# A change to a kernel

A Trainium2 kernel in Tile. Each change is traced through the code before it is run; then its result is given, and at the end why.

## The inputs

From the reference program:

~~~python
D_MODEL = 1024
BATCH = 1
SEQ = 512
DEPTH = 2
N_EVEN = (DEPTH + 1) // 2
N_ODD = DEPTH // 2
NORM_EPS = 1e-6
ROPE_THETA = 10000.0
NEG_INF = -1e30
DN_HEADS = 4
DN_HEAD_DIM = 128
DN_WIDTH = DN_HEADS * DN_HEAD_DIM
DN_CONV = 3
DN_CHUNK = 64
DN_COLS = 4 * DN_WIDTH + 4 * DN_HEADS
DIL_HEADS = 8
DIL_HEAD_DIM = 64
DIL_WIDTH = DIL_HEADS * DIL_HEAD_DIM
DIL_PATTERNS = ((128, 1), (512, 4), (2048, 16))
AB_IN = DN_COLS + 3 * DIL_WIDTH
AB_OUT = DN_WIDTH + DIL_WIDTH
RET_HEADS = 4
RET_KEY_DIM = 64
RET_VAL_DIM = 128
RET_QK = RET_HEADS * RET_KEY_DIM
RET_V = RET_HEADS * RET_VAL_DIM
RET_CHUNK = 64
RET_COLS = 2 * RET_QK + 2 * RET_V
HY_WIDTH = 512
HY_SHORT = 3
HY_EMB = 33
HY_ORDER = 64
HY_TARGET = 1e-2
HY_FAST = 0.3
HY_SLOW = 1.5
CD_IN = RET_COLS + 3 * HY_WIDTH
CD_OUT = RET_V + HY_WIDTH
D_FF = 2816
FFN_CONV = 3
kernel_name = 'bidir_hybrid_deltanet_dilated_retention_hyena'
f32 = jnp.float32
~~~

The reference program's inputs, by name, type and shape:

~~~text
x: float32 [1, 512, 1024]
norm_mix: float32 [2, 1024]
norm_ffn: float32 [2, 1024]
final_norm: float32 [1024]
ab_w_in: float32 [1, 1024, 3600]
dn_conv_w: float32 [1, 3, 1536]
dn_a_log: float32 [1, 2, 4]
dn_dt_bias: float32 [1, 2, 4]
dn_norm_w: float32 [1, 128]
ab_w_out: float32 [1, 1024, 1024]
cd_w_in: float32 [1, 1024, 3072]
ret_log_decay: float32 [1, 2, 4]
hy_conv_w: float32 [1, 3, 1536]
hy_conv_b: float32 [1, 1536]
hy_w1: float32 [1, 33, 64]
hy_b1: float32 [1, 64]
hy_f1: float32 [1, 64]
hy_w2: float32 [1, 64, 64]
hy_b2: float32 [1, 64]
hy_f2: float32 [1, 64]
hy_w3: float32 [1, 64, 1024]
hy_bias: float32 [1, 512]
cd_w_out: float32 [1, 1024, 1024]
ffn_w_in: float32 [2, 1024, 5632]
ffn_conv_w: float32 [2, 3, 2816]
ffn_conv_b: float32 [2, 2816]
ffn_w_out: float32 [2, 2816, 1024]
~~~

## The kernel

This version passes the check below. Parts that the changes do not touch are left out, as marked.

~~~python
import math
from contextlib import ExitStack
import numpy as np
import concourse.bass as bass
import concourse.tile as tile
from concourse import mybir
F32 = mybir.dt.float32
F32R = mybir.dt.float32r
AF = mybir.ActivationFunctionType
ALU = mybir.AluOpType
AX = mybir.AxisListType
PSUM = bass.MemoryType.PSUM
S = 512
D = 1024
DFF = 2816
NT = 4
# ... lines 17 to 19 left out
def host_constants():
# ... lines 21 to 39 left out
    cs = np.cos(th).astype(f32)
# ... lines 41 to 44 left out
    wf = np.full((128, 4), 2.0 / 1024, f32)
    wf[0, 0] = 1.0 / 1024
# ... lines 47 to 53 left out
    st = np.arange(511, dtype=f32) / f32(511)
    d0, d1 = f32(math.log(1e-2) / 1.5), f32(math.log(1e-2) / 0.3)
    dl = np.abs(np.concatenate([d0 * (f32(1) - st) + d1 * st, [d1]]).astype(f32))
    c["decay"] = np.exp((-tl[:, None] * dl[None, :]).astype(f32).astype(np.float64)).astype(f32)
    return c
def bc(ap, shape):
    return ap.to_broadcast(shape)
# ... lines 61 to 71 stand in the diff
            self.ss[t] = k.sm.tile([128, 4], F32, tag="ss", name="ss", bufs=8)
        jk = k.sm.tile([128, 512], F32, tag="jk", name="jk", bufs=1)
        k.nc.scalar.activation(jk, k.x[:, t, half * 512:half * 512 + 512], AF.Square, scale=1.0 / 32,
                               accum_out=self.ss[t][:, half:half + 1])
    def scale(self, t):
        k, ss = self.k, self.ss[t]
        nc = k.nc
        self.square(t, 1)
        nc.gpsimd.tensor_scalar(ss[:, 2:3], ss[:, 0:1], ss[:, 1:2], EPS, op0=ALU.add, op1=ALU.add)
        nc.gpsimd.tensor_tensor(ss[:, 3:4], ss[:, 2:3], k.mhalf[:, 0:1], op=ALU.pow)
        xn = k.xp.tile([128, D], F32, tag="xn", name="xn")
# ... lines 83 to 88 stand in the diff
        if self.h is None:
            self.h = [[k.big.tile([128, 4, S], F32R, tag="h", name=f"h{n}{g}") for g in range(2)] for n in "hl"]
        xn = self.xn[t]
        for g in range(2):
            pt = k.wk((128, 4, 128), "nt")
            for j in range(4):
                kk = 4 * g + j
                k.nc.tensor.transpose(pt[:, j, :], xn[:, kk * 128:kk * 128 + 128], k.ident)
            sl = slice(t * 128, t * 128 + 128)
            k.split(self.h[0][g][:, :, sl], self.h[1][g][:, :, sl], pt)
    def ht(self, k, sl=slice(0, S)):
        return [v[k // 4][:, k % 4, sl] for v in self.h]
class K:
    def __init__(self, ctx, tc, I):
        self.tc, self.nc, self.I = tc, tc.nc, I
        nc = self.nc
        pool = lambda n, b, **kw: ctx.enter_context(tc.tile_pool(name=n, bufs=b, **kw))
        self.cst = pool("cst", 1)
        self.big = pool("big", 4)
        self.wp = pool("wp", 2)
        self.yp = pool("yp", 4)
# ... lines 110 to 124 stand in the diff
        return self.ps.tile(list(shape), F32, tag="wk", name=nm)
    def split(self, hi, lo, src):
        self.nc.scalar.copy(hi, src)
        self.nc.vector.tensor_sub(lo, src, hi)
    def want_cols(self, w, c0, n=128):
        self.queue.append((w[:, c0:c0 + n].rearrange("(k p) c -> p k c", p=128), [128, KT, n]))
    def want_rows(self, w, r0, nk, c0=0):
        self.queue.append((w[r0:r0 + nk * 128, c0:c0 + 512].rearrange("(k p) c -> p k c", p=128), [128, nk, 512]))
    def fetch(self):
        src, shape = self.queue.pop(0)
        raw = self.wp.tile(shape, F32, tag="raw", name="raw", bufs=3)
# ... lines 136 to 142 stand in the diff
            self.fetch()
        return self.ready.pop(0)
    def mm3(self, out, a, b, start, stop):
        mm = self.nc.tensor.matmul
        mm(out, a[0], b[0], start=start, stop=False)
        mm(out, a[0], b[1], start=False, stop=False)
        mm(out, a[1], b[0], start=False, stop=stop)
    def proj_t(self, w, n, out, sl=slice(0, S)):
        for k in range(KT):
            self.mm3(out, (w[0][:, k, :], w[1][:, k, :]), n.ht(k, sl), k == 0, k == KT - 1)
    def first(self, n, left, cols):
        ws, accs = [], []
# ... lines 155 to 157 left out
        for half in range(2):
# ... lines 159 to 164 left out
    def proj_tok(self, n, out_fn, filler=None):
        accs = [self.acc(nm=f"pt{t}") for t in range(NT)]
        for c in range(4):
            w = self.get()
            for t in range(NT):
                for j in range(2):
                    kk = 2 * c + j
# ... lines 172 to 205 stand in the diff
                self.want_rows(w, r0 + j * 128, 2, half * 512)
    def conv3(self, out, ps, w, o, b=None):
        nc = self.nc
        w0, w1, w2 = [w[:, k:k + 1] for k in o]
        if b is None:
# ... lines 211 to 228 left out
    def rstd(self, ss, scale, eps, out):
        nc = self.nc
        t = self.sm.tile(list(ss.shape), F32, tag="rst", name="rst")
        nc.gpsimd.tensor_scalar(t, ss, scale, eps, op0=ALU.mult, op1=ALU.add)
        nc.gpsimd.tensor_tensor(out, t, self.mhalf[:, :ss.shape[1]], op=ALU.pow)
    def y_tiles(self):
        return [[self.yp.tile([128, 2, S], F32R, tag="y", name=f"y{n}{a}") for a in range(2)] for n in "hl"]
# ... lines 236 to 241 stand in the diff
            for f in range(g0, g1):
                self.want_cols(win, f * 128)
                self.want_cols(win, DFF + f * 128)
            self.want_out(wout, g0 * 128, g1 - g0)
    def ffn(self, l, norm, left, nxt):
        nc = self.nc
        NF = DFF // 128
        with ExitStack() as ctx:
            fp = ctx.enter_context(self.tc.tile_pool(name=f"ffn{l}", bufs=1))
            cw = self.ffn_cw[l]
            for g0, g1 in ((0, 12), (12, 22)):
                gh, gl = [], []
                for f in range(g0, g1):
# ... lines 255 to 262 left out
                    sl = fp.tile([128, S], F32, tag="sl", name="sl", bufs=2)
                    nc.scalar.activation(sl, c, AF.Silu)
                    nc.vector.tensor_mul(sl, up, sl)
                    hi = fp.tile([128, S], F32R, tag="ghi", name="ghi", bufs=12)
                    lo = fp.tile([128, S], F32R, tag="glo", name="glo", bufs=12)
# ... lines 268 to 274 stand in the diff
        self.ffn_cw = [self.rows_t(self.cst, [I["ffn_conv_w"][l].rearrange("k (f p) -> (k f) p", p=128),
                                              I["ffn_conv_b"][l].rearrange("(f p) -> f p", p=128)], f"ffncw{l}") for l in range(2)]
    def load_rope(self, pool):
        rope = pool.tile([128, 2, S], F32, name="rope")
        self.nc.sync.dma_start(rope, self.I["rope"])
        return rope
    def rope_split(self, pool, rope, ps, tag, bufs, scale=1.0):
# ... lines 282 to 290 left out
        hi = pool.tile([128, S], F32R, tag=tag + "h", name=tag + "h", bufs=bufs)
        lo = pool.tile([128, S], F32R, tag=tag + "l", name=tag + "l", bufs=bufs)
        self.split(hi, lo, t)
        return hi, lo
    def want_dilated(self):
# ... lines 296 to 301 left out
                for k in range(4):
                    self.want_rows(w, k * 256, 2, B0 + 1024)
# ... lines 304 to 310 stand in the diff
            dp = ctx.enter_context(self.tc.tile_pool(name="dil", bufs=1))
            rope = self.load_rope(dp)
# ... lines 313 to 323 left out
                st = self.sm.tile([128, 6], F32, tag="st", name="st", bufs=8)
# ... lines 325 to 336 left out
            def turn(p, i):
                for e in range(2):
                    tp = self.wk((128, 4, 128), "tp")
                    for j in range(4):
                        nc.tensor.transpose(tp[:, j, :], sm[p, i, e][:, j * 128:j * 128 + 128], self.ident)
                    t = dp.tile([128, 4, 128], F32, tag="pT", name="pT", bufs=4)
                    (V.tensor_copy if e else nc.scalar.copy)(t, tp)
                    pT[p, i, e] = t
# ... lines 345 to 361 left out
            for u in range(len(units) + 3):
                if u < len(units):
                    scores(*units[u])
                if 0 <= u - 2 < len(units):
                    turn(*units[u - 2])
                if 0 <= u - 3:
# ... lines 368 to 374 stand in the diff
        for which in (1, 0, 2):
            for h in range(4):
# ... lines 377 to 392 stand in the diff
            nc.tensor.transpose(bt[:, c, :], bs[:, c * 128:(c + 1) * 128], self.ident[:16, :16])
        T = lambda nm, sh=(128, 4, 8): dp.tile(list(sh), F32, name=nm)
# ... lines 395 to 402 left out
        V.tensor_scalar(e, e, 1.0, None, op0=ALU.add)
# ... lines 404 to 406 left out
        V.tensor_tensor(u, u, y, op=ALU.min)
        nc.scalar.activation(e, u, AF.Exp)
        nc.scalar.activation(row[:, 1, :], row[:, 1, :], AF.Exp)
        V.tensor_scalar(u, e, 1.0, None, op0=ALU.add)
        nc.scalar.activation(g, u, AF.Ln)
        V.tensor_scalar(u, u, -1.0, None, op0=ALU.add)
        V.tensor_scalar(g2, u, 0.0, None, op0=ALU.is_equal)
        V.tensor_tensor(u, u, g2, op=ALU.add)
        V.reciprocal(u, u)
        V.tensor_tensor(g2, g2, e, op=ALU.mult)
        V.tensor_tensor(e, e, u, op=ALU.mult)
        V.tensor_tensor(g, g, e, op=ALU.mult)
        V.tensor_tensor(g, g, g2, op=ALU.add)
        V.tensor_scalar(y, y, 0.0, None, op0=ALU.max)
        V.tensor_tensor(g, g, y, op=ALU.add)
# ... lines 422 to 431 left out
        self.eG = [eg[:, 32 * d:32 * d + 16].rearrange("p (c h) -> p c h", c=4) for d in range(2)]
        self.eR = [eg[:, 32 * d + 16:32 * d + 32].rearrange("p (c h) -> p c h", c=4) for d in range(2)]
        self.eT = eg[:, 64:96].rearrange("p (c d) -> p c d", c=4)
        self.neG = T("neG", (128, 2, 4, 4))
# ... lines 436 to 451 stand in the diff
            if which == 2:
                nc.scalar.copy(V_[:, :, h, :], tp)
                return
            ss = self.sm.tile([128, 4], F32, tag="dss", name="dss", bufs=2)
            for cc in range(4):
                jk = self.sm.tile([128, 128], F32, tag="jk2", name="jk2", bufs=1)
                nc.scalar.activation(jk, tp[:, cc, :], AF.Square, accum_out=ss[:, cc:cc + 1])
            r = self.sm.tile([128, 4, 1], F32, tag="dr", name="dr", bufs=2)
            self.rstd(ss, 1.0, 1e-6, r[:, :, 0])
# ... lines 461 to 539 stand in the diff
                        s_ = P[d][r, 4 * c:4 * c + 4, r]
                        if d == 0:
# ... lines 542 to 628 stand in the diff
                if st:
                    for d, c in enumerate(cs):
# ... lines 631 to 646 stand in the diff
                for d, c in enumerate(cs):
# ... lines 648 to 655 stand in the diff
                        for h in range(4):
# ... lines 657 to 663 stand in the diff
                            nc.tensor.matmul(sp[d][:, h, :], kd[:, h, :], vn[d][:, h, :], start=True, stop=True)
                        for h in range(4):
                            if st:
# ... lines 667 to 698 stand in the diff
            for s in range(2):
                self.want_cols(w, which * 256 + s * 128)
# ... lines 701 to 703 left out
    def retention(self, n, left):
        nc, I = self.nc, self.I
        V = nc.vector
        with ExitStack() as ctx:
            rp = ctx.enter_context(self.tc.tile_pool(name="ret", bufs=1))
# ... lines 709 to 732 left out
            def scores(h):
                q, k = qk[0, h // 2], qk[1, h // 2]
                r = slice(64 * (h % 2), 64 * (h % 2) + 64)
                for j in range(4):
                    sp = self.wk(nm="rsp")
                    self.mm3(sp, [a[r, j * 128:(j + 1) * 128] for a in k], [a[r, :] for a in q], True, True)
                    t = rp.tile([128, S], F32, tag=f"sd{j}", name=f"sd{j}", bufs=2)
                    o = 384 - 128 * j
# ... lines 741 to 747 stand in the diff
                    scores(h + 1)
                for i in range(4):
                    for j in range(4):
                        nc.tensor.matmul(O[i][:, h, :], sd[h, j][:, i * 128:(i + 1) * 128], v[:, j, h * 128:(h + 1) * 128], start=(j == 0), stop=(j == 3))
            Os = []
            for t in range(4):
# ... lines 754 to 763 stand in the diff
    def sin_layer(self, hp, o, ps, b, f):
        nc = self.nc
        V = nc.vector
        a = self.g2(hp, "sa")[:64]
        n = self.g2(hp, "sn")[:64]
        V.tensor_scalar(a, ps, b, f, op0=ALU.add, op1=ALU.mult)
# ... lines 770 to 773 left out
        c2 = math.floor((2 * math.pi - c1) * 2 ** 20) / 2 ** 20
# ... lines 775 to 780 left out
        nc, I = self.nc, self.I
        h2 = hp.tile([64, S], F32, name="h2")
        ws = hp.tile([64, 2, 512], F32, name="ws")
# ... lines 784 to 792 left out
        for i, nm in enumerate(("hy_b1", "hy_f1", "hy_b2", "hy_f2")):
# ... lines 794 to 796 left out
        ps = self.wk((64, S), "hm")
# ... lines 798 to 801 left out
        ps = self.wk((64, S), "hm")
# ... lines 803 to 810 left out
    def hyena(self, n):
        nc, I = self.nc, self.I
        V = nc.vector
        with ExitStack() as ctx:
            hp = ctx.enter_context(self.tc.tile_pool(name="hy", bufs=1))
# ... lines 816 to 819 left out
            wf = hp.tile([128, 4], F32, name="wf")
# ... lines 821 to 826 left out
            def turn(ct):
                tp = self.wk((128, 4, 128), "tp")
                for t in range(4):
                    nc.tensor.transpose(tp[:, t, :], u[:, ct, t * 128:(t + 1) * 128], self.ident)
                for a in range(2):
                    self.split(uh[a][:, :, ct * 128:(ct + 1) * 128], ul[a][:, :, ct * 128:(ct + 1) * 128], tp[:, 2 * a:2 * a + 2, :])
# ... lines 833 to 837 left out
                    v.append(tile_("tab", F32R))
                self.split(tab[i][0][k], tab[i][1][k], raw)
            for ct in range(4):
                for which in (2, 1, 0):
# ... lines 842 to 849 left out
                    elif which == 0:
                        turn(pend)
                        pend = None
                if ct == 0:
                    next(mlp)
                elif ct == 1:
                    hid, ws3 = next(mlp)
                else:
# ... lines 858 to 867 stand in the diff
                    ps = self.wk(nm="fp")
# ... lines 869 to 872 left out
                    self.split(hs[0][:, t, :], hs[1][:, t, :], dc)
                return [[x[:, t, :] for t in range(4)] for x in hs]
            H = []
            Hn = hp.tile([128, 512], F32, name="Hn")
# ... lines 877 to 890 stand in the diff
                    V.memset(Hi[0:1, 0, :], 0.0)
# ... lines 892 to 899 stand in the diff
                V.tensor_mul(b, vp, H[1][:, ft, :])
                nc.gpsimd.tensor_sub(a, a, b)
                c, d = self.xp.tile([128, S], F32, tag="xn", name="zc"), self.xp.tile([128, S], F32, tag="xn", name="zd")
                V.tensor_mul(c, vp, hb)
# ... lines 904 to 915 left out
            for ct in range(4):
                ps = self.acc(nm="yp")
                c = slice(ct * 128, ct * 128 + 128)
                for i, Zx in enumerate(Z):
                    for ft in range(4):
                        self.mm3(ps, [z[:, ft, c] for z in Zx], [tb[ft] for tb in tab[i]], i + ft == 0, i + ft == 4)
                t = self.xp.tile([128, S], F32, tag="xn", name="yt")
# ... lines 923 to 929 stand in the diff
    I, nc = k.I, k.nc
# ... lines 931 to 936 left out
    k.want_out(I["cd_w_out"][0], 0, 4)
# ... lines 938 to 962 stand in the diff
_INS = ['x', 'norm_mix', 'norm_ffn', 'final_norm', 'ab_w_in', 'dn_conv_w', 'dn_a_log', 'dn_dt_bias',
# ... lines 964 to 970 left out
    arrays, I = {}, {}
# ... lines 972 to 975 left out
        I[n] = nc.dram_tensor(f"in_{n}_dram", a.shape, mybir.dt.from_np(a.dtype), kind="ExternalInput").ap()
# ... lines 977 to 982 left out
~~~

## The check

Each version is built for the chip and then run in the instruction-level simulator with its race detector on. The run must end, and the outputs must be finite and agree with the reference within bounds. A version can fail by a data race, a semaphore race, a deadlock, NaN or inf, wrong values, a read of memory that it has not written, or a refusal by the build. The simulator fills memory that was never written with NaN and refuses most reads of bytes that still belong to an earlier tile. Tile gives a tile its slot at its first write; tiles of one tag take their slots in the order in which the code first writes them, while other ready work may be reordered; a deadlock over slots is found when the kernel is built.

## Change 1, to the kernel above

~~~diff
--- before.py
+++ after.py
@@ -61,11 +61,11 @@
 class Norm:
     out = None
     def __init__(self, k, src):
-        self.k = k
-        nc = k.nc
-        self.w = k.cst.tile([128, D], F32, tag="nrow", name="nrow")
-        nc.sync.dma_start(self.w, bc(src, [128, D]))
+        self.k, self.src = k, src
         self.ss, self.xn, self.h = {}, {}, None
+    def load(self):
+        self.w = self.k.cst.tile([128, D], F32, tag="nrow", name="nrow")
+        self.k.nc.sync.dma_start(self.w, bc(self.src, [128, D]))
     def square(self, t, half):
         k = self.k
         if half == 0:
@@ -83,6 +83,8 @@
         for h in range(2):
             sl = slice(h * 512, h * 512 + 512)
             nc.vector.scalar_tensor_tensor(xn[:, sl], k.x[:, t, sl], ss[:, 3:4], self.w[:, sl], op0=ALU.mult, op1=ALU.mult)
+            if self.out is not None:
+                nc.sync.dma_start(self.out[t * 128:t * 128 + 128, sl], xn[:, sl])
         self.xn[t] = xn
     def turn(self, t):
         k = self.k
@@ -110,15 +112,15 @@
         self.xp = pool("xp", 2)
         self.sm = pool("sm", 4)
         self.ps = pool("ps", 4, space=PSUM)
-        self.x = self.cst.tile([128, NT, D], F32, name="x")
         self.ident = self.cst.tile([128, 128], F32, name="ident")
         self.mhalf = self.cst.tile([128, 4], F32, name="mhalf")
         nc.sync.dma_start(self.ident, I["ident"])
         nc.vector.memset(self.mhalf, -0.5)
-        self.queue, self.ready = [], []
-    def load_x(self, x):
-        for t in range(NT):
-            self.nc.sync.dma_start(self.x[:, t, :], x[0, t * 128:(t + 1) * 128, :])
+        self.queue, self.ready, self.pool_lo = [], [], False
+    def new_x(self, nm="x"):
+        return self.cst.tile([128, NT, D], F32, tag="x", name=nm)
+    def load_x(self, t):
+        self.nc.sync.dma_start(self.x[:, t, :], self.I["x"][0, t * 128:(t + 1) * 128, :])
     def acc(self, shape=(128, 512), nm="acc"):
         return self.ps.tile(list(shape), F32, tag="acc", name=nm)
     def wk(self, shape=(128, 512), nm="wk"):
@@ -136,7 +138,8 @@
         self.nc.sync.dma_start(raw, src)
         hi = self.wp.tile(shape, F32R, tag="whi", name="whi", bufs=WB)
         lo = self.wp.tile(shape, F32R, tag="wlo", name="wlo", bufs=WB)
-        self.split(hi, lo, raw)
+        self.nc.scalar.copy(hi, raw)
+        (self.nc.gpsimd if self.pool_lo else self.nc.vector).tensor_tensor(lo, raw, hi, op=ALU.subtract)
         self.ready.append((hi, lo))
     def get(self):
         while self.queue and len(self.ready) < 2:
@@ -172,34 +175,47 @@
                     self.mm3(accs[t], n.ht(kk, slice(t * 128, t * 128 + 128)), (w[0][:, j, :], w[1][:, j, :]), kk == 0, kk == KT - 1)
         for t in range(NT):
             out_fn(t, accs[t])
+    def out_unit(self, ws, y, t, half, nxt=None, acc=None, k0=0, start=True):
+        if acc is None:
+            acc = self.acc(nm="oacc")
+        n = 2 * len(ws)
+        for j in range(n):
+            self.mm3(acc, y(k0 + j, t), [v[:, j % 2, :] for v in ws[j // 2]], start and j == 0, j == n - 1)
+        xs = self.x[:, t, half * 512:half * 512 + 512]
+        self.nc.vector.tensor_add(xs, acc, xs)
+        if nxt:
+            if half:
+                nxt.scale(t)
+            else:
+                nxt.square(t, 0)
+    def out_proj4(self, y, nxt=None, order=(0, 1, 2, 3), before={}):
+        if nxt:
+            nxt.load()
+        ws = [self.get() for _ in range(4)]
+        for i, t in enumerate(order):
+            before.get(i, lambda: None)()
+            for half in range(2):
+                self.out_unit(ws[2 * half:2 * half + 2], y, t, half, nxt)
+            if nxt and i and nxt.out is None:
+                nxt.turn(order[i - 1])
+        return [order[-1]]
     def out_proj(self, y, nk, nxt=None):
-        nc = self.nc
+        if nxt:
+            nxt.load()
         for half in range(2):
             accs = [self.acc(nm=f"oacc{t}") for t in range(NT)]
-            done = 0
-            while done < nk:
-                n = min(4, nk - done)
-                ws = [self.get() for _ in range(n // 2)]
-                last = done + n == nk
+            n = nk - 8 if half else nk - 2
+            for k0 in range(0, n, 2):
+                w = self.get()
                 for t in range(NT):
-                    for j in range(n):
-                        kk = done + j
-                        a = [v[kk][:, t * 128:t * 128 + 128] for v in y]
-                        self.mm3(accs[t], a, [v[:, j % 2, :] for v in ws[j // 2]], kk == 0, kk == nk - 1)
-                    if last:
-                        xs = self.x[:, t, half * 512:half * 512 + 512]
-                        nc.vector.tensor_add(xs, accs[t], xs)
-                        if nxt and half:
-                            nxt.scale(t)
-                            if nxt.out is not None:
-                                nc.sync.dma_start(nxt.out[t * 128:t * 128 + 128, :], nxt.xn[t])
-                            elif t >= 2:
-                                nxt.turn(t - 2)
-                done += n
-            if nxt and not half:
-                for t in range(NT):
-                    nxt.square(t, 0)
-        return [2, 3]
+                    for j in range(2):
+                        self.mm3(accs[t], y(k0 + j, t), [v[:, j, :] for v in w], k0 + j == 0, False)
+            ws = [self.get() for _ in range((nk - n) // 2)]
+            for t in range(NT):
+                self.out_unit(ws, y, t, half, nxt, accs[t], n, False)
+                if nxt and half and t and nxt.out is None:
+                    nxt.turn(t - 1)
+        return [3]
     def want_out(self, w, r0, nk):
         for half in range(2):
             for j in range(0, nk, 2):
@@ -236,6 +252,9 @@
     @staticmethod
     def y_list(yh, yl):
         return [[v[p // 2][:, p % 2, :] for p in range(4)] for v in (yh, yl)]
+    @staticmethod
+    def by_tile(y):
+        return lambda k, t: [v[k][:, t * 128:t * 128 + 128] for v in y]
     def want_ffn(self, l):
         win, wout = self.I["ffn_w_in"][l], self.I["ffn_w_out"][l]
         for g0, g1 in ((0, 12), (12, 22)):
@@ -268,7 +287,7 @@
                     self.split(hi, lo, sl)
                     gh.append(hi)
                     gl.append(lo)
-                r = self.out_proj((gh, gl), g1 - g0, nxt if g1 == NF else None)
+                r = self.out_proj(self.by_tile((gh, gl)), g1 - g0, nxt if g1 == NF else None)
         return r
     def load_ffn_consts(self):
         I = self.I
@@ -304,7 +323,7 @@
         for p in range(2, 4):
             self.want_cols(w, B0 + p * 128)
             self.want_cols(w, B0 + 512 + p * 128)
-    def dilated(self, n, left):
+    def dilated(self, n, left, tail):
         nc, I = self.nc, self.I
         V = nc.vector
         with ExitStack() as ctx:
@@ -368,7 +387,9 @@
                     pv(*units[u - 3])
                 if later and u in (0, 1, 4, 5):
                     project(*later.pop(0))
-            return self.y_list(yh, yl)
+                if tail and u >= 16:
+                    tail.pop(0)()
+            return self.by_tile(self.y_list(yh, yl))
     def want_delta(self):
         w = self.I["ab_w_in"][0]
         self.want_cols(w, 2048, 16)
@@ -377,16 +398,20 @@
                 self.want_cols(w, which * 512 + h * 128)
         for k in range(4):
             self.want_rows(w, k * 256, 2, 1536)
-    def w2(self, dp, nm, shape=(128, 4, 128)):
-        return dp.tile(list(shape), F32, tag="w2", name=nm, bufs=9)
+    def s2(self, nm):
+        n = len(self.scr)
+        self.scri = (self.scri + 1) % n
+        return self.scr[self.scri]
+    def s2h(self, nm):
+        return self.s2(nm).rearrange("p (a b) -> p a b", a=4)
+    def delta_first(self, n):
+        self.bap = self.acc((16, S), "bap")
+        self.proj_t(self.get(), n, self.bap)
     def gates(self, dp, n):
         nc, I = self.nc, self.I
         V = nc.vector
-        ba = self.get()
-        bp = self.acc((16, S), "bap")
-        self.proj_t(ba, n, bp)
-        bs = self.w2(dp, "bas", (128, S))[:16]
-        V.tensor_copy(bs, bp)
+        bs = self.s2("bas")[:16]
+        V.tensor_copy(bs, self.bap)
         yield
         bt = self.wk((128, 4, 16), "bat")
         for c in range(4):
@@ -436,16 +461,15 @@
         for d in range(2):
             V.tensor_scalar(self.neG[:, d], self.eG[d], -1.0, None, op0=ALU.mult)
         self.beta, self.g = beta, g
-    def delta_prep(self, dp, n):
+    def delta_prep(self, dp, n, K_, Q_, V_, Z_):
         nc, I = self.nc, self.I
         V = nc.vector
         cw = self.rows_t(dp, [I["dn_conv_w"][0].rearrange("k (f p) -> (k f) p", p=128)], "dncw")
-        Q_, K_, V_ = [dp.tile([128, 4, 4, 128], F32, name=x) for x in ("qtok", "ktok", "vtok")]
-        Z_ = dp.tile([128, 4, 512], F32, name="ztok")
         gates = self.gates(dp, n)
         next(gates)
-        pend = None
-        def turn(sl, which, h):
+        pend = []
+        def turn():
+            sl, which, h = pend.pop(0)
             tp = self.wk((128, 4, 128), "tp")
             for cc in range(4):
                 nc.tensor.transpose(tp[:, cc, :], sl[:, cc * 128:(cc + 1) * 128], self.ident)
@@ -461,79 +485,92 @@
             if which == 0:
                 nc.gpsimd.tensor_scalar(r, r, 128 ** -0.5, None, op0=ALU.mult)
             V.tensor_tensor((Q_, K_)[which][:, :, h, :], tp, bc(r, [128, 4, 128]), op=ALU.mult)
-        for i, (which, h) in enumerate([(w_, h_) for w_ in (1, 0, 2) for h_ in range(4)]):
+        def tile(which, h):
             f = which * 4 + h
             ap = self.acc(nm="ap")
             self.proj_t(self.get(), n, ap)
-            c = self.w2(dp, "c", (128, S))
+            c = self.s2("c")
             self.conv3(c, ap, cw, (f, 12 + f, 24 + f))
-            sl = self.w2(dp, "sl", (128, S))
-            nc.scalar.activation(sl, c, AF.Silu)
-            if pend:
-                turn(*pend)
-            pend = (sl, which, h)
-            if i in (1, 11):
+            nc.scalar.activation(c, c, AF.Silu)
+            pend.append((c, which, h))
+        for i, (which, h) in enumerate([(w_, h_) for w_ in (1, 0) for h_ in range(4)]):
+            tile(which, h)
+            if i:
+                turn()
+            if i in (1, 7):
                 next(gates, None)
-        zs = []
+        tile(2, 0)
+        turn()
+        yield
+        for h in range(1, 4):
+            tile(2, h)
+            turn()
+            yield
+        turn()
+        yield
         self.proj_tok(n, lambda t, a: nc.scalar.activation(Z_[:, t, :], a, AF.Silu))
-        turn(*pend)
         for t in range(4):
             zv = Z_[:, t, :].rearrange("p (h e) -> p h e", h=4)
             nc.gpsimd.tensor_tensor(zv, zv, bc(self.dnw[:, None, :], [128, 4, 128]), op=ALU.mult)
-        return Q_, K_, V_, Z_
-    def deltanet(self, n, mid=None):
+        yield
+    def deltanet(self, n, yb, nxt):
         nc, I = self.nc, self.I
         V = nc.vector
         with ExitStack() as ctx:
             dp = ctx.enter_context(self.tc.tile_pool(name="dn", bufs=1))
+            scr = self.new_x("scr").rearrange("p a (b c) -> p (a b) c", b=2)
+            self.scr, self.scri = [scr[:, i] for i in range(6)], 0
             self.tri = dp.tile([128, 5, 128], F32, name="tri")
             nc.sync.dma_start(self.tri, I["tri"])
             self.ones = dp.tile([128, 128], F32, name="ones")
             nc.vector.memset(self.ones, 1.0)
             self.dnw = dp.tile([128, 128], F32, name="dnw")
             nc.sync.dma_start(self.dnw, bc(I["dn_norm_w"], [128, 128]))
-            mraw = self.w2(dp, "mraw", (128, 256)).rearrange("p (a b) -> p a b", a=2)
+            mraw = self.s2("mraw")[:, :256].rearrange("p (a b) -> p a b", a=2)
             nc.sync.dma_start(mraw, I["maskneg"])
             mneg = dp.tile([128, 2, 128], F32R, name="mneg")
             V.tensor_copy(mneg, mraw)
             identr = dp.tile([128, 128], F32R, name="identr")
             V.tensor_copy(identr, self.ident)
-            Qt, Kt, Vt, Zt = self.delta_prep(dp, n)
+            Qt, Kt, Vt = [dp.tile([128, 4, 4, 128], F32, name=x) for x in ("qtok", "ktok", "vtok")]
+            Zt = dp.tile([128, 4, 512], F32, name="ztok")
+            kT = dp.tile([128, 4, 4, 128], F32, name="kT")
+            P = [dp.tile([128, 16, 128], F32, name=f"P{d}") for d in range(2)]
+            Ai = [dp.tile([128, 2, 4, 128], F32, tag="ai", name=f"A{st}", bufs=4) for st in range(4)]
+            prep = self.delta_prep(dp, n, Kt, Qt, Vt, Zt)
+            next(prep)
             beta, g = self.beta, self.g
-            kT = dp.tile([128, 4, 4, 128], F32, name="kT")
-            P = [self.big.tile([128, 16, 128], F32, tag="h", name=f"P{d}") for d in range(2)]
-            Ai = [self.big.tile([128, 4, 4, 128], F32, tag="h", name=f"A{d}") for d in range(2)]
-            Bt = dp.tile([128, 32, 32], F32, tag="sub", name="Bt", bufs=3)
-            qTs, kks, kqs = {}, {}, {}
+            Bt = self.xp.tile([128, 32, 32], F32, tag="xn", name="Bt")
+            qTs, kks, kqs, gms = {}, {}, {}, {}
             def turn(c):
-                qTs[c] = self.w2(dp, "qT")
+                qTs[c] = self.s2h("qT")
                 for out, src in ((kT[:, c], Kt), (qTs[c], Qt)):
                     tp = self.wk((128, 4, 128), "tp")
                     for h in range(4):
                         nc.tensor.transpose(tp[:, h, :], src[:, c, h, :], self.ident)
                     nc.scalar.copy(out, tp)
             def products(c):
-                kkp, kqp = self.acc((128, 4, 128), "kkp"), self.acc((128, 4, 128), "kqp")
+                kkp, kqp = self.wk((128, 4, 128), "kkp"), self.wk((128, 4, 128), "kqp")
                 for h in range(4):
                     nc.tensor.matmul(kkp[:, h, :], kT[:, c, h, :], kT[:, c, h, :], start=True, stop=True)
                 for h in range(4):
                     nc.tensor.matmul(kqp[:, h, :], kT[:, c, h, :], qTs[c][:, h, :], start=True, stop=True)
-                kks[c], kqs[c] = self.w2(dp, "kk"), self.w2(dp, "kq")
+                kks[c], kqs[c] = self.s2h("kk"), qTs[c]
                 V.tensor_tensor(kks[c], kkp, bc(self.tri[:, 4:5, :], [128, 4, 128]), op=ALU.mult)
                 nc.scalar.copy(kqs[c], kqp)
             def decays(c):
                 for d in range(2):
-                    gm = self.w2(dp, "gm")
+                    gm = self.s2h("gm")
                     nc.gpsimd.tensor_tensor(gm, bc(self.tri[:, 2 * d + 1:2 * d + 2, :], [128, 4, 128]), bc(g[:, c, 4 * d:4 * d + 4, None], [128, 4, 128]), op=ALU.mult)
                     ps = self.wk((128, 4, 128), "dps")
                     nc.tensor.matmul(ps, identr, bc(mneg[:, d:d + 1, :], [128, 4, 128]), start=True, stop=False)
                     for h in range(4):
                         nc.tensor.matmul(ps[:, h, :], gm[:, h, :], self.tri[:, 2 * d, :], start=False, stop=(h == 3))
-                    dt = self.w2(dp, "dt")
+                    dt = gm
                     nc.scalar.activation(dt, ps, AF.Exp)
                     for h in range(4):
                         V.scalar_tensor_tensor(P[d][:, 4 * c + h, :], kks[c][:, h, :], beta[:, c, 4 * d + h:4 * d + h + 1], dt[:, h, :], op0=ALU.mult, op1=ALU.mult)
-                    nc.gpsimd.tensor_tensor(Ai[d][:, c], kqs[c], dt, op=ALU.mult)
+                    nc.gpsimd.tensor_tensor(Ai[3 - c if d else c][:, d], kqs[c], dt, op=ALU.mult)
                     for q in range(4):
                         r = slice(32 * q, 32 * q + 32)
                         o = Bt[r, 16 * d + 4 * c:16 * d + 4 * c + 4, :]
@@ -542,87 +579,104 @@
                             nc.scalar.copy(o, s_)
                         else:
                             V.transpose(o, s_)
-            turn(0)
             for c in range(4):
-                if c < 3:
-                    turn(c + 1)
+                turn(c)
+                next(prep)
                 products(c)
                 decays(c)
-            L = dp.tile([128, 32, 32], F32, tag="sub", name="L", bufs=3)
+            L = self.xp.tile([128, 32, 32], F32, tag="xn", name="L")
             V.transpose(L.rearrange("p a b -> p (a b)"), Bt.rearrange("p m s -> p s m"))
-            X = dp.tile([128, 32, 32], F32, tag="sub", name="X", bufs=3)
-            nc.gpsimd.memset(X, 0.0)
-            nc.gpsimd.memset(X.rearrange("p a b -> p (a b)")[:, 0:1024:33], 1.0)
-            tm = dp.tile([128, 256], F32, tag="subt", name="subt")
+            tm = dp.tile([128, 256], F32, name="tm")
+            X = scr[:, 6:8].rearrange("p a (b c) -> p (a b) c", c=32)
+            Xf = scr[:, 6:8].rearrange("p a b -> p (a b)")
+            nc.gpsimd.memset(Xf, 0.0)
+            nc.gpsimd.memset(Xf[:, 0:1024:33], 1.0)
+            self.pool_lo = True
+            next(prep)
             for j in range(31):
                 a, m = 31 - j, j + 1
                 t_ = tm[:, :a * m].rearrange("p (a b) -> p a b", a=a)
                 V.tensor_tensor(t_, bc(L[:, j + 1:, j:j + 1], [128, a, m]), bc(X[:, j:j + 1, :m], [128, a, m]), op=ALU.mult)
                 V.tensor_tensor(X[:, j + 1:, :m], X[:, j + 1:, :m], t_, op=ALU.subtract)
-            if mid:
-                mid()
-            Y1 = dp.tile([128, 32, 32], F32, tag="sub", name="Y1", bufs=3)
-            Y2 = dp.tile([128, 32, 32], F32, tag="sub", name="Y2", bufs=3)
+            Y1 = self.xp.tile([128, 32, 32], F32, tag="xn", name="Y1")
+            Y2 = self.xp.tile([128, 32, 32], F32, tag="xn", name="Y2")
             V.transpose(Y1.rearrange("p a b -> p (a b)"), X.rearrange("p a b -> p b a"))
-            V.transpose(Y2.rearrange("p a b -> p (a b)"), X.rearrange("p a b -> p a b"))
+            V.transpose(Y2.rearrange("p a b -> p (a b)"), Xf)
+            self.x = self.new_x()
+            for t in range(NT):
+                self.load_x(t)
+            self.pool_lo = False
+            wb = [self.get() for _ in range(4)]
+            units = [(t, half) for half in range(2) for t in range(NT)]
+            def fill():
+                t, half = units.pop(0)
+                self.out_unit(wb[2 * half:2 * half + 2], yb, t, half)
+            big = [self.big.tile([128, 4, S], F32, tag="h", name=f"s{i}") for i in range(4)]
+            self.scr = [big[i][:, j] for i in range(2) for j in range(4)] + [big[2][:, 0], big[2][:, 1]]
+            St = [big[2][:, 2 + d].rearrange("p (a b) -> p a b", a=4) for d in range(2)]
+            O = [big[3][:, c].rearrange("p (a b) -> p a b", a=4) for c in range(4)]
             Yu, Yv = (Y2, Y1), (Y1, Y2)
             blk = lambda b: slice(32 * b, 32 * b + 32)
             pairs = [(0, 0, 1), (0, 2, 3), (1, 1, 0), (1, 3, 2)]
-            T32 = self.w2(dp, "T32", (128, 16, 32))
+            T32 = self.s2("T32").rearrange("p (a b) -> p a b", a=16)
             ps = [self.wk((128, 16, 32), "m32") for _ in pairs]
             for m in range(16):
                 for (d, s, o), p in zip(pairs, ps):
                     nc.tensor.matmul(p[blk(o), m, :], P[d][blk(s), m, blk(o)], Yv[d][blk(s), :, 16 * d + m], start=True, stop=True, tile_position=(32 * s, 32 * o))
             for i, ((d, s, o), p) in enumerate(zip(pairs, ps)):
                 (V.tensor_copy if i % 2 else nc.scalar.copy)(T32[blk(o)], p[blk(o)])
-            ps = [self.acc((128, 16, 32), "m32b") for _ in pairs]
+            for q in range(4):
+                for d in range(2):
+                    (V.tensor_copy, nc.scalar.copy)[d](P[d][blk(q), :, blk(q)], Yu[d][blk(q), :, 16 * d:16 * d + 16].rearrange("p a m -> p m a"))
+            fill()
+            ps = [self.wk((128, 16, 32), "m32b") for _ in pairs]
             for m in range(16):
                 for (d, s, o), p in zip(pairs, ps):
                     nc.tensor.matmul(p[blk(s), m, :], T32[blk(o), m, :], Yu[d][blk(o), :, 16 * d + m], start=True, stop=True, tile_position=(32 * o, 32 * s))
-            for q in range(4):
-                for d in range(2):
-                    (nc.scalar.copy, nc.gpsimd.tensor_copy)[d](P[d][blk(q), :, blk(q)], Yu[d][blk(q), :, 16 * d:16 * d + 16].rearrange("p a m -> p m a"))
             for i, ((d, s, o), p) in enumerate(zip(pairs, ps)):
                 if i % 2:
                     V.tensor_scalar(P[d][blk(s), :, blk(o)], p[blk(s)], -1.0, None, op0=ALU.mult)
                 else:
                     nc.scalar.mul(P[d][blk(s), :, blk(o)], p[blk(s)], -1.0)
+            fill()
             half = lambda b: slice(64 * b, 64 * b + 64)
             vt = []
             for c in range(4):
-                v_ = self.w2(dp, "v64", (128, 4, 64))
+                v_ = self.s2("v64")[:, :256].rearrange("p (a b) -> p a b", a=4)
                 for d in range(2):
                     p = self.wk((128, 4, 128), "vp")
                     for h in range(4):
                         nc.tensor.transpose(p[:, h, :], P[d][:, 4 * c + h, :], self.ident)
                     (V.tensor_copy if d else nc.scalar.copy)(v_[half(d)], p[half(d), :, half(d)])
                 vt.append(v_)
-            T64 = dp.tile([128, 16, 64], F32, tag="sub", name="T64", bufs=3)
+            T64 = [self.s2("T64").rearrange("p (a b) -> p a b", a=8) for _ in range(2)]
             for c2 in range(2):
-                ps = [self.acc((128, 8, 64), "m64") for _ in range(2)]
+                ps = [self.wk((128, 8, 64), "m64") for _ in range(2)]
                 for m in range(8):
                     for d in range(2):
                         mm_ = 8 * c2 + m
                         nc.tensor.matmul(ps[d][half(1 - d), m, :], P[d][half(d), mm_, half(1 - d)], vt[mm_ // 4][half(d), mm_ % 4, :], start=True, stop=True, tile_position=(64 * d, 64 * (1 - d)))
                 for d in range(2):
-                    (V.tensor_copy if d else nc.scalar.copy)(T64[half(1 - d), 8 * c2:8 * c2 + 8, :], ps[d][half(1 - d)])
+                    (V.tensor_copy if d else nc.scalar.copy)(T64[c2][half(1 - d)], ps[d][half(1 - d)])
+            fill()
             for c2 in range(2):
                 ps = [self.wk((128, 8, 64), "m64b") for _ in range(2)]
                 for m in range(8):
                     for d in range(2):
                         mm_ = 8 * c2 + m
-                        nc.tensor.matmul(ps[d][half(d), m, :], T64[half(1 - d), mm_, :], P[d][half(1 - d), mm_, half(1 - d)], start=True, stop=True, tile_position=(64 * (1 - d), 64 * d))
+                        nc.tensor.matmul(ps[d][half(d), m, :], T64[c2][half(1 - d), m, :], P[d][half(1 - d), mm_, half(1 - d)], start=True, stop=True, tile_position=(64 * (1 - d), 64 * d))
                 for d in range(2):
                     o = P[d][half(d), 8 * c2:8 * c2 + 8, half(1 - d)]
                     if d:
                         V.tensor_scalar(o, ps[d][half(d)], -1.0, None, op0=ALU.mult)
                     else:
                         nc.scalar.mul(o, ps[d][half(d)], -1.0)
+            fill()
             U = P
-            Oh = [dp.tile([128, 2, 4, 128], F32, tag="sub", name=f"O{a}", bufs=3) for a in range(2)]
-            O = [Oh[c // 2][:, c % 2] for c in range(4)]
-            St = [dp.tile([128, 4, 128], F32, name=f"St{d}") for d in range(2)]
-            yh, yl = self.y_tiles()
+            ya = {}
+            def ya_tile(c):
+                ya[c] = dp.tile([128, 2, 4, 128], F32R, tag="ai", name=f"ya{c}", bufs=4)
+                return ya[c]
             for st in range(4):
                 cs = (st, 3 - st)
                 kp, rr, vn, qd, sp, op = {}, {}, {}, {}, {}, {}
@@ -631,16 +685,15 @@
                         kp[d] = self.wk((128, 4, 128), "kp")
                         for h in range(4):
                             nc.tensor.matmul(kp[d][:, h, :], kT[:, c, h, :], St[d][:, h, :], start=True, stop=True)
-                        rr[d] = self.w2(dp, "rr")
+                        rr[d] = self.s2h("rr")
                         for h in range(4):
                             V.scalar_tensor_tensor(rr[d][:, h, :], kp[d][:, h, :], self.neG[:, d, c, h:h + 1], Vt[:, c, h, :], op0=ALU.mult, op1=ALU.add)
                     for d, c in enumerate(cs):
-                        qs = self.w2(dp, "qs")
-                        nc.gpsimd.tensor_tensor(qs, Qt[:, c], bc(self.eG[d][:, c, :, None], [128, 4, 128]), op=ALU.mult)
+                        qd[d] = self.s2h("qd")
+                        nc.gpsimd.tensor_tensor(qd[d], Qt[:, c], bc(self.eG[d][:, c, :, None], [128, 4, 128]), op=ALU.mult)
                         qp = self.wk((128, 4, 128), "qp")
                         for h in range(4):
-                            nc.tensor.transpose(qp[:, h, :], qs[:, h, :], self.ident)
-                        qd[d] = self.w2(dp, "qd")
+                            nc.tensor.transpose(qp[:, h, :], qd[d][:, h, :], self.ident)
                         nc.scalar.copy(qd[d], qp)
                 else:
                     rr = {d: Vt[:, c] for d, c in enumerate(cs)}
@@ -648,8 +701,9 @@
                     vp = self.wk((128, 4, 128), "vnp")
                     for h in range(4):
                         nc.tensor.matmul(vp[:, h, :], U[d][:, 4 * c + h, :], rr[d][:, h, :], start=True, stop=True)
-                    vn[d] = self.w2(dp, "vn")
+                    vn[d] = self.s2h("vn")
                     V.tensor_tensor(vn[d], vp, bc(beta[:, c, 4 * d:4 * d + 4, None], [128, 4, 128]), op=ALU.mult)
+                fill()
                 for d, c in enumerate(cs):
                     op[d] = self.acc((128, 4, 128), "op")
                     if st:
@@ -657,7 +711,7 @@
                             nc.tensor.matmul(op[d][:, h, :], qd[d][:, h, :], St[d][:, h, :], start=(h == 0), stop=False)
                 if st < 3:
                     for d, c in enumerate(cs):
-                        kd = self.w2(dp, "kd")
+                        kd = self.s2h("kd")
                         nc.gpsimd.tensor_tensor(kd, Kt[:, c], bc(self.eR[d][:, c, :, None], [128, 4, 128]), op=ALU.mult)
                         sp[d] = self.wk((128, 4, 128), "sp")
                         for h in range(4):
@@ -667,32 +721,36 @@
                                 V.scalar_tensor_tensor(St[d][:, h, :], St[d][:, h, :], self.eT[:, c, 4 * d + h:4 * d + h + 1], sp[d][:, h, :], op0=ALU.mult, op1=ALU.add)
                         if not st:
                             V.tensor_copy(St[d], sp[d])
-                for d, c in enumerate(cs):
+                if st == 3:
+                    for c in (1, 2):
+                        self.gated_turn(O[c], ya_tile(c))
+                for d in ((1, 0) if st == 3 else (0, 1)):
+                    c = cs[d]
                     for h in range(4):
-                        nc.tensor.matmul(op[d][:, h, :], Ai[d][:, c, h, :], vn[d][:, h, :], start=(st == 0), stop=(st == 0 or h == 3))
+                        nc.tensor.matmul(op[d][:, h, :], Ai[st][:, d, h, :], vn[d][:, h, :], start=(st == 0), stop=(st == 0 or h == 3))
                     if st < 2:
                         nc.scalar.copy(O[c], op[d])
                     else:
                         V.tensor_tensor(O[c], op[d], O[c], op=ALU.add)
-                if st >= 2:
-                    for c in sorted(cs, reverse=(st == 3)):
-                        self.gated_out(O, Zt, yh, yl, c)
-            return self.y_list(yh, yl)
-    def gated_out(self, O, Z, yh, yl, c):
+                        self.gated_norm(O[c], Zt, c)
+            return self.out_proj4(lambda k, t: [ya[t][:, x, k, :] for x in range(2)], nxt, (1, 2, 0, 3),
+                                  {1: lambda: self.gated_turn(O[0], ya_tile(0)), 2: lambda: self.gated_turn(O[3], ya_tile(3))})
+    def gated_norm(self, O, Z, c):
         nc = self.nc
         ss = self.sm.tile([128, 4], F32, tag="dss", name="dss", bufs=2)
         for h in range(4):
             jk = self.sm.tile([128, 128], F32, tag="jk2", name="jk2", bufs=1)
-            nc.scalar.activation(jk, O[c][:, h, :], AF.Square, accum_out=ss[:, h:h + 1])
+            nc.scalar.activation(jk, O[:, h, :], AF.Square, accum_out=ss[:, h:h + 1])
         r = self.sm.tile([128, 4], F32, tag="dr", name="dr", bufs=2)
         self.rstd(ss, 1.0 / 128, EPS, r)
         for h in range(4):
-            nc.vector.scalar_tensor_tensor(O[c][:, h, :], O[c][:, h, :], r[:, h:h + 1], Z[:, c, h * 128:(h + 1) * 128], op0=ALU.mult, op1=ALU.mult)
+            nc.vector.scalar_tensor_tensor(O[:, h, :], O[:, h, :], r[:, h:h + 1], Z[:, c, h * 128:(h + 1) * 128], op0=ALU.mult, op1=ALU.mult)
+    def gated_turn(self, O, y):
+        nc = self.nc
         tp = self.wk((128, 4, 128), "tp")
         for h in range(4):
-            nc.tensor.transpose(tp[:, h, :], O[c][:, h, :], self.ident)
-        for a in range(2):
-            self.split(yh[a][:, :, c * 128:(c + 1) * 128], yl[a][:, :, c * 128:(c + 1) * 128], tp[:, 2 * a:2 * a + 2, :])
+            nc.tensor.transpose(tp[:, h, :], O[:, h, :], self.ident)
+        self.split(y[:, 0], y[:, 1], tp)
     def want_retention(self):
         w = self.I["cd_w_in"][0]
         for which in range(2):
@@ -741,7 +799,6 @@
                     V.tensor_mul(t, sp, gen[:, h, o:o + 512])
                     sd[h, j] = t
             scores(0)
-            self.proj_tok(n, lambda t, a: nc.scalar.activation(Z[:, t, :], a, AF.Silu))
             O = [self.acc((128, 4, 128), f"ro{t}") for t in range(4)]
             for h in range(4):
                 if h < 3:
@@ -754,10 +811,16 @@
                 o = rp.tile([128, 4, 128], F32, tag=f"sd{t}", name=f"ros{t}", bufs=2)
                 (V.tensor_copy if t % 2 else nc.scalar.copy)(o, O[t])
                 Os.append(o)
-            yh, yl = self.y_tiles()
+            self.proj_tok(n, lambda t, a: nc.scalar.activation(Z[:, t, :], a, AF.Silu))
+            y = {}
+            def turn(t):
+                y[t] = self.yp.tile([128, 2, 4, 128], F32R, tag="y", name=f"yc{t}")
+                self.gated_turn(Os[t], y[t])
             for t in range(4):
-                self.gated_out(Os, Z, yh, yl, t)
-            return self.y_list(yh, yl)
+                self.gated_norm(Os[t], Z, t)
+            turn(0)
+            turn(1)
+            self.out_proj4(lambda k, t: [y[t][:, x, k, :] for x in range(2)], before={1: lambda: turn(2), 2: lambda: turn(3)})
     @staticmethod
     def g2(hp, nm, dt=F32):
         return hp.tile([128, S], dt, tag="g2", name=nm, bufs=G2)
@@ -858,10 +921,11 @@
                     for k in range(4):
                         table(ct - 2, k)
             uu = self.y_list(uh, ul)
-            def dft(out, i, ft, src):
-                f = slice(ft * 128, ft * 128 + 128)
+            def dft(outs, src):
                 for t in range(4):
-                    self.mm3(out, [v[t][:, f] for v in tab[i]], [v[t] for v in src], t == 0, t == 3)
+                    for out, i, ft in outs:
+                        f = slice(ft * 128, ft * 128 + 128)
+                        self.mm3(out, [v[t][:, f] for v in tab[i]], [v[t] for v in src], t == 0, t == 3)
             def filt(i):
                 hs = [self.big.tile([128, 4, S], F32R, tag="h", name=f"hs{i}{x}") for x in "hl"]
                 for t in range(4):
@@ -877,14 +941,14 @@
             hss = [filt(0), filt(1)]
             for i in range(2):
                 Hi = hp.tile([128, 4, 512], F32, name=f"H{i}")
+                ps = [self.acc(nm="hps") for _ in range(4)]
+                dft([(ps[ft], i, ft) for ft in range(4)], hss[i])
                 for ft in range(4):
-                    ps = self.acc(nm="hps")
-                    dft(ps, i, ft, hss[i])
-                    nc.scalar.activation(Hi[:, ft, :], ps, AF.Copy, scale=wf[:, ft:ft + 1])
+                    nc.scalar.activation(Hi[:, ft, :], ps[ft], AF.Copy, scale=wf[:, ft:ft + 1])
                 H.append(Hi)
                 if i == 0:
                     ps = self.acc(nm="hps")
-                    dft(ps, 1, 0, hss[0])
+                    dft([(ps, 1, 0)], hss[0])
                     nc.gpsimd.tensor_copy(Hn, Hi[:, 0, :])
                     nc.scalar.activation(Hn[0:1, :], ps[0:1, :], AF.Copy, scale=wf[0:1, 0:1])
                 else:
@@ -892,8 +956,7 @@
             Z = [[self.big.tile([128, 4, S], F32R, tag="h", name=f"z{i}{x}") for x in "hl"] for i in range(2)]
             for ft in range(4):
                 up, vp = self.acc(nm="ur"), self.acc(nm="us")
-                dft(up, 0, ft, uu)
-                dft(vp, 1, ft, uu)
+                dft([(up, 0, ft), (vp, 1, ft)], uu)
                 hb = Hn if ft == 0 else H[0][:, ft, :]
                 a, b = tile_("za"), tile_("zb")
                 V.tensor_mul(a, up, H[0][:, ft, :])
@@ -923,7 +986,7 @@
                 V.scalar_tensor_tensor(t, u[:, ct, :], cw[:, 48 + ct:49 + ct], ps, op0=ALU.mult, op1=ALU.add)
                 V.tensor_mul(t, t, x0[:, ct, :])
                 self.split(yh[ct // 2][:, ct % 2, :], yl[ct // 2][:, ct % 2, :], t)
-            return self.y_list(yh, yl)
+            return self.by_tile(self.y_list(yh, yl))
 WB = 4
 G2 = 18
 def body(k, out):
@@ -938,25 +1001,27 @@
     k.want_hyena()
     k.want_out(I["cd_w_out"][0], 512, 4)
     k.want_ffn(1)
-    k.load_x(I["x"])
     n = Norm(k, I["norm_mix"][0:1, :])
+    k.x = k.new_x()
+    k.load_x(0)
+    n.load()
+    for t in range(1, NT):
+        k.load_x(t)
     for t in range(NT):
         n.square(t, 0)
         n.scale(t)
         if t >= 1:
             n.turn(t - 1)
+    yb = k.dilated(n, [3], [lambda: k.delta_first(n)])
     k.load_ffn_consts()
-    yb = k.dilated(n, [3])
     m = Norm(k, I["norm_ffn"][0:1, :])
-    ya = k.deltanet(n, lambda: k.out_proj(yb, 4))
-    left = k.out_proj(ya, 4, m)
+    left = k.deltanet(n, yb, m)
     n = Norm(k, I["norm_mix"][1:2, :])
     left = k.ffn(0, m, left, n)
-    yc = k.retention(n, left)
-    k.out_proj(yc, 4)
+    k.retention(n, left)
     yd = k.hyena(n)
     m = Norm(k, I["norm_ffn"][1:2, :])
-    left = k.out_proj(yd, 4, m)
+    left = k.out_proj4(yd, m)
     n = Norm(k, I["final_norm"][None, :])
     n.out = out
     k.ffn(1, m, left, n)
~~~

### Trace

1. The diff in order.
- `Norm`: `nrow` (cst, one slot) is written in `load`; the output DMA goes per half.
- `K`: `x` becomes tag `x` with one slot; `fetch` may subtract on GpSimd.
- `out_unit`, `out_proj4` and `out_proj` rewritten: `acc` banks, up to four held weight pairs, `y` callables.
- `dilated`: `tail` pops at `u >= 16`.
- deltanet: tag `w2` gives way to `scr` (x slot, then `big`); `P` and `Ai` go to `dp`; `Bt`, `L`, `Y1`, `Y2` go to tag `xn`; `ya` shares tag `ai`.
- Retention: `proj_tok` moves after the O copies; `y` is per token tile.
- Hyena: `dft` takes several outputs. `body`: reordered.

2. Norm and x. Does every `scale` have a loaded `self.w`? The first norm calls `n.load()`; every later one is passed as `nxt`, and both projections open with `nxt.load()`. The single nrow slot frees after the previous norm's scales, all earlier in code. Tag `x` holds x, then `scr`, then x. The first x is last read by `n.scale(3)`, and nothing changed it, so `load_x(t)` from DRAM restores the right residual before the first `fill`.

3. Is `self.bap` always set? The printed loop is `range(len(units) + 3)`. Eight heads in pairs give four p, and S=512 gives four i, so 16 units and u up to 18; u=16 pops the tail. `later` is drained by u=5, so the next get is the 16-column weight that `want_delta` queues first. The list of units itself is left out; eight heads and four score tiles support 16. `bap` keeps one of four acc banks until `V.tensor_copy(bs, self.bap)`.

4. Scratch rotation in prep, six slots: mraw 1, bas 2, the first c 3, the second c 4. `gates` resumes at i=1 and transposes `bs` before slot 2 returns (c5, c0, c1, c2 follow). `pend` holds at most two tiles. Chunk trip: qT, c, kk, gm, gm is five takes. With qT at a, c is a+1, kk a+2, gm a+3 and a+4; the next chunk takes a+5, then c at a, whose kq use has ended, and the turn of a+1 precedes kk at a+1. No live value is overwritten. `kqs[c] = qTs[c]` is written after `kqp` read qT, and `dt = gm` after the matmuls read gm; both are overlaps within one tile, which Tile orders.

5. Generator count. The first `next(prep)` yields after `tile(2, 0)`; four in the chunk loop cover h=1..3 and the last `turn()`; the sixth runs `proj_tok` and ends at the closing yield. `gates` is still advanced three times. V is complete before the recurrence reads it.

6. X lives in `scr[:, 6:8]`, outside the six rotating slots: 2·512 = 1024 = 32·32 elements, all memset, with ones at stride 33. `xn` has two slots: Bt, L, then Y1 needs Bt freed (read into L) and Y2 needs L freed (solve done). Both Y copies precede x's reload in code, and that reload waits for scr to be released. No scr reader depends on the new x, so there is no cycle.

7. The second scratch has ten slots in big[0], big[1] and half of big[2]; St takes big[2][:, 2:4] and O takes big[3]. T32, four v64 and two T64 make seven takes. In the recurrence, st≥1 takes rr, qd, vn, kd twice each, eight, so qd and vn survive to the last matmul of that step. `scri` carries over from six slots to ten, and the modulus keeps it in range. The `h` slots free after `proj_tok`, the last reader of `n.h`. T32 is written on all blocks (o = 1, 3, 0, 2), each T64 and v64 on both halves, St at st=0.

8. Weight slots: can holding four `wb` with WB=4 deadlock? The fourth `get` also fetches a fifth pair, which waits for `wb[0]`. Its last read is the fourth fill (t=3, half 0), which uses only `wb[0]`, `wb[1]`, yb and x; none needs the fifth pair, and other ready work may pass the blocked copy. Eight fills are called: four before the loop and four in it. `out_proj4` then reads pairs five to eight, whose slots the fills free. Queue order (half 0 pairs, then half 1) matches `ws[2 * half:2 * half + 2]`.

9. Tag `ai`: four Ai, then ya1, ya2, ya0, ya3. At st=3 ya1 and ya2 take slots of Ai[0] and Ai[1], last read at st 0 and 1; ya0 and ya3 follow Ai[2] and Ai[3]. Backward chunk c is stored at `3 - c`, exactly its step. O[1] and O[2] get their second add and norm at st=2 (cs = 2, 1), before their `gated_turn`.

10. The tightest slot order: `nxt.turn(1)` at i=1 first-writes four `h` tiles, while big[3] is still needed by `gated_turn(O[3])` at i=2. The last write, h[1][1], waits for that. Does `gated_turn(O[3])` wait on it in turn? The blocked subtraction holds one wk bank of four; tp takes another, ya3 needs only Ai[3], and xn frees after the transposes, not after the split. There is no cycle; the blocked work resumes after O[3] is transposed.

11. FFN `out_proj`: nk=12 or 10. Half 0 sums n=10 or 8, then one pair; half 1 n=4 or 2, then four pairs. `out_unit` continues with start False and k0=n, stopping at the last j. Each acc owns its 2 KiB bank, so interleaving clears no other group's bits; the Trainium skill's PSUM page limits that clear to the output's bank and quadrants. `left=[3]` matches the form `dilated` already used.

12. Retention: four acc banks for O are copied to Os before `proj_tok` takes four. Os uses the sd tags' two slots after old scores are read. The y tiles are 4 KiB each, four slots, yb done. Hyena: four `hps` accs, then a fifth waiting on an activation that depends only on its own bank; ur/us pairs use two.

13. Operands. GpSimd's subtract has raw, hi and lo all in SBUF. The diagonal copies into P leave GpSimd for VectorE and ScalarE, one input each. T32 and T64 tile positions keep the former operand partitions, with a separate bank per pair or d. Space in dn: out go 18432+12288+1024+4096 = 35840 bytes, in come 16384+16384+1024 = 33792, so it shrinks. Whether a left-out line still names `w2` is not visible.

14. Weighing: no printed line gives a race, stale read or cycle. The riskiest access is `h[1][1]` taking big[3]'s slot while O[3] awaits transposition; `2: lambda: self.gated_turn(O[3], ya_tile(3))` closes it, needing nothing from the blocked write. The forecast is a pass, with residual doubt over slot scheduling.

Verdict before the run: it passes the check (chance of passing: 77 in 100).

### Result

The version passed the check.

## Why change 1 passed

A near version produced NaN or inf:

~~~text
NonfiniteError: dt.float32@s3_2589_set+384:[[2048, 128], [1, 128]]_acted has 16384 nonfinite elements, 100%
~~~

From that version to this one:

~~~diff
--- before.py
+++ after.py
@@ -500,10 +500,13 @@
             if i in (1, 7):
                 next(gates, None)
+        tile(2, 0)
+        turn()
         yield
-        for h in range(4):
+        for h in range(1, 4):
             tile(2, h)
             turn()
             yield
         turn()
+        yield
         self.proj_tok(n, lambda t, a: nc.scalar.activation(Z_[:, t, :], a, AF.Silu))
         for t in range(4):
~~~

The riskiest spot is the last Q tile of `delta_prep`. The loop `for i, (which, h) in enumerate(...)` turns one tile late: `tile(which, h)` for i=7 is Q head 3, and the `turn()` after it handles Q head 2. Q head 3 is then still in `pend`. In this version `tile(2, 0)` and `turn()` follow before the first `yield`, so that turn writes `Qt[:, c, 3, :]` for all four c. Only then does `deltanet` run `turn(0)`, which transposes `src[:, c, h, :]` of `Kt` and `Qt`.

The near version yielded straight after the loop. The turn of Q head 3 came inside the `next(prep)` that follows `turn(c)`, so chunk 0 read head 3 unwritten. The message fits: step 2048 is the row of the `[128, 4, S]` tile `big[3]` that holds O, offset 384 = 3·128 is chunk 0, head 3, and 128·128 = 16384 elements are all nonfinite. The tile it names, `s3`, is `big[3]`; the unwritten source is likely `Qt`, since K head 3 was turned at i=4 and V is read later.

Both versions yield six times, so the count of yields does not decide. The rule, from the code and the checker, is that the bytes of a tile that are read must be written earlier in program order than the read.

On a chip. No chip run of this version is shown, and a pass in the simulator leaves that open.

The trace in hindsight. The forecast was right. Step 5 came nearest: it counted the yields and closed V ("V is complete before the recurrence reads it"), but never asked whether Q head 3 is turned before `turn(0)`, the place where the near version broke. Step 14 names another access as riskiest.

Step 4, "is five takes": true for chunks 0 to 2; chunk 3's `next(prep)` calls no `tile`, so it is four. Step 7, "st≥1 takes rr, qd, vn, kd twice each, eight": at st=3 `kd` is skipped, so six. Neither changes its conclusion.

Step 3 rested on the left-out list of units; step 13 left open an unseen `w2`. The pass settles both for the simulator, and finds no slot deadlock in steps 8 and 10.

To carry over. When a producer is split into a generator whose last stage (`turn`) runs one tile behind its first (`tile`), list what is still pending at each yield and check that the code run after that yield reads none of it; counting yields is not enough.
